# A change to a kernel

A Trainium2 kernel in raw Bass. Each change is traced through the code before it is run; then its result is given, and at the end why.

## The inputs

From the reference program:

~~~python
D_MODEL = 2048
BATCH = 1
SEQ = 512
DEPTH = 1
HEAD_DIM = 128
MIX_WIDTH = D_MODEL
N_RET_HEADS = MIX_WIDTH // HEAD_DIM // 2
N_DIFF_HEADS = MIX_WIDTH // HEAD_DIM // 2
RET_DK = HEAD_DIM
RET_DV = HEAD_DIM
RET_WIDTH = N_RET_HEADS * RET_DV
DIFF_DQK = HEAD_DIM // 2
DIFF_DV = HEAD_DIM
DIFF_WIDTH = N_DIFF_HEADS * DIFF_DV
D_FF = 4 * D_MODEL
RET_CHUNK = 128
Q_BLOCK = 128
ROPE_THETA = 500000.0
RET_THETA = 10000.0
DIFF_ROT_DIM = DIFF_DQK // 4
NORM_EPS = 1e-6
GN_EPS = 1e-5
IN_SPLITS = (RET_WIDTH, RET_WIDTH, RET_WIDTH, RET_WIDTH,
             N_DIFF_HEADS * 2 * DIFF_DQK, N_DIFF_HEADS * 2 * DIFF_DQK, DIFF_WIDTH)
IN_WIDTH = sum(IN_SPLITS)
kernel_name = "hybrid_retention_diffattn_block"
_drawn_inputs = setup_inputs
def setup_inputs(seed: int = 0) -> dict:
    key = jax.random.key(seed)
    ks = jax.random.split(key, 18)
    f32 = jnp.float32
    x = jax.random.normal(ks[0], (BATCH, SEQ, D_MODEL), f32)
    c = jax.random.normal(ks[1], (BATCH, D_MODEL), f32)
    w_ada = jax.random.normal(ks[2], (DEPTH, D_MODEL, 6 * D_MODEL), f32) * (0.5 * D_MODEL ** -0.5)
    b_ada = jax.random.normal(ks[3], (DEPTH, 6 * D_MODEL), f32) * 0.02
    norm1_w = 1.0 + 0.05 * jax.random.normal(ks[4], (DEPTH, D_MODEL), f32)
    norm2_w = 1.0 + 0.05 * jax.random.normal(ks[5], (DEPTH, D_MODEL), f32)
    w_in = jax.random.normal(ks[6], (DEPTH, D_MODEL, IN_WIDTH), f32) * D_MODEL ** -0.5
    ret_gn_w = 1.0 + 0.05 * jax.random.normal(ks[7], (DEPTH, RET_WIDTH), f32)
    diff_lq1 = 0.1 * jax.random.normal(ks[8], (DEPTH, DIFF_DQK), f32)
    diff_lk1 = 0.1 * jax.random.normal(ks[9], (DEPTH, DIFF_DQK), f32)
    diff_lq2 = 0.1 * jax.random.normal(ks[10], (DEPTH, DIFF_DQK), f32)
    diff_lk2 = 0.1 * jax.random.normal(ks[11], (DEPTH, DIFF_DQK), f32)
    diff_subln_w = 1.0 + 0.05 * jax.random.normal(ks[12], (DEPTH, DIFF_WIDTH), f32)
    w_out = jax.random.normal(ks[13], (DEPTH, MIX_WIDTH, D_MODEL), f32) * MIX_WIDTH ** -0.5
    w_mlp1 = jax.random.normal(ks[14], (DEPTH, D_MODEL, D_FF), f32) * D_MODEL ** -0.5
    w_mlp2 = jax.random.normal(ks[15], (DEPTH, D_FF, D_MODEL), f32) * D_FF ** -0.5
    final_norm_w = 1.0 + 0.05 * jax.random.normal(ks[16], (D_MODEL,), f32)
    return {"x": x, "c": c, "w_ada": w_ada, "b_ada": b_ada, "norm1_w": norm1_w,
            "norm2_w": norm2_w, "w_in": w_in, "ret_gn_w": ret_gn_w,
            "diff_lq1": diff_lq1, "diff_lk1": diff_lk1, "diff_lq2": diff_lq2,
            "diff_lk2": diff_lk2, "diff_subln_w": diff_subln_w, "w_out": w_out,
            "w_mlp1": w_mlp1, "w_mlp2": w_mlp2, "final_norm_w": final_norm_w}
def setup_inputs(seed=0):
    import zlib
    import numpy as np
    out = dict(_drawn_inputs(seed))
    spreads = {}
    factors = {'norm1_w': 3.733,
     'ret_gn_w': 8.0,
     'diff_lq1': 5.977,
     'diff_lk1': 64.0,
     'diff_lq2': 64.0,
     'diff_subln_w': 32.2,
     'norm2_w': 8.0,
     'diff_lk2': 8.0}
    for name, (base, spread) in spreads.items():
        noise = np.random.default_rng([zlib.crc32(name.encode()), seed]).standard_normal(out[name].shape)
        drawn = base * np.exp(spread * noise) if base else spread * noise
        out[name] = __import__('jax').numpy.asarray(drawn.astype(out[name].dtype))
    for name, factor in factors.items():
        out[name] = (out[name] * factor).astype(out[name].dtype)
    return out
~~~

## The kernel

This version passes the check below. Parts that the changes do not touch are left out, as marked.

~~~python
from contextlib import ExitStack
import numpy as np
import concourse.bass as bass
from concourse import mybir
F32 = mybir.dt.float32
F32R = mybir.dt.float32r
BF16 = mybir.dt.bfloat16
ALU = mybir.AluOpType
ACT = mybir.ActivationFunctionType
AX_X = mybir.AxisListType.X
P128 = 128
D = 2048
TOK = 512
KT = D // P128
TB = TOK // P128
HD = 128
NRET = 8
NDIF = 8
DQK = HD // 2
FF = 4 * D
HALF = D // 2
NORM_EPS = 1e-6
GN_EPS = 1e-5
LAM_INIT = 0.8 - 0.6
QK_SCALE = float(DQK) ** -0.5
# ... lines 26 to 29 left out
BLOCKS = 8
CHUNK = BLOCKS * P128
NRAW = 4
NW = 2
NADA = 4
NADA_1 = 6
MLP_GROUPS = FF // P128 // BLOCKS
EARLY = 4
FIRST = KT
C_DIF = FIRST + 6 * EARLY + 8 * (NRET - 1 - EARLY)
C_OUT = C_DIF + 6 * NDIF
C_MLP = C_OUT + 2 * KT
PER_GROUP = 4 * BLOCKS
# ... lines 43 to 48 stand in the diff
    return Count(A_RET + 2 * (COLS_6 * (h - 1) if h <= EARLY else C_LAST))
ADA_6 = (0, 1, 1, 2, 0, 1)
ADA_8 = (1,) * 8
ADA_LAST = (0, 1, 1, 2, 0, 0)
COLS_6, COLS_8, COLS_LAST = sum(ADA_6), sum(ADA_8), sum(ADA_LAST)
# ... lines 54 to 57 left out
K_GROUPS = ((0,),) + tuple((k, k + 1) for k in range(1, KT - 1, 2)) + ((KT - 1,),)
GROUP_OF = {k: g for g, ks in enumerate(K_GROUPS) for k in ks}
# ... lines 60 to 62 left out
STRIP = [0, 512, 896, 1152]
STRIPS = 1280
ROWS = [0, 128, 384, 768]
V_B1, V_B, V_N1, V_N2, V_FIN, V_HEAD = 0, 32, 96, 112, 128, 144
N_VEC = 160
class Count:
    def __init__(self, base, *terms):
        self.base, self.terms = base, terms
    def __add__(self, n):
        return Count(self.base + n, *self.terms)
    def value(self, per=1, add=0):
        total = self.base // per + add
        for factor, register in self.terms:
            assert factor % per == 0
            total = (factor // per) * register + total
        return total
    def place(self, ring):
        assert all(factor % ring == 0 for factor, _ in self.terms)
        return self.base % ring
    def above(self, n):
        return bool(self.terms) or self.base >= n
# ... lines 84 to 99 left out
def block_kernel(nc, x_t, c, ada, weights, vecs, lams, rot, decay, ident_in, mask_in, out):
    with ExitStack() as ctx:
        def sb(name, shape, dt=F32):
            return ctx.enter_context(nc.sbuf_tensor(name, shape, dt))
        def sem(name):
            return ctx.enter_context(nc.semaphore(name))
        raw = sb("raw", [P128, NRAW, CHUNK])
        w_hi = sb("w_hi", [P128, NW, CHUNK], F32R)
        w_lo = sb("w_lo", [P128, NW, CHUNK], F32R)
        act_hi = sb("act_hi", [P128, KT, TOK], F32R)
        act_lo_at = ExitStack()
        act_lo = act_lo_at.enter_context(nc.sbuf_tensor("act_lo", [P128, KT, TOK], F32R))
        act_lo_at.close()
        rows_out = sb("rows_out", [P128, TB, D])
        xy = sb("xy", [P128, KT, TOK])
# ... lines 115 to 119 left out
        ident = ident_r[:].bitcast(F32)
        ln_shift = sb("ln_shift", [P128, 1])
        minus_half = sb("minus_half", [P128, TB])
        mod1 = sb("mod1", [P128, KT, 2])
        modr = sb("modr", [P128, 4, KT])
        amul = sb("amul", [P128, 2, KT])
# ... lines 126 to 129 left out
        tok_v = sb("tok_v", [P128, TB])
        tok_r = sb("tok_r", [P128, TB])
# ... lines 132 to 143 left out
        sq, sq_head, ve = in_turn([("sq", pair, F32)], [("sq_head", row, F32), ("ve", row, F32)])
        hf, o_sb, sq_hi = in_turn([("hf", pair, F32)], [("o_sb", row, F32), ("sq_hi", row, F32R)])
        _, v_lo, rot_a, rot_b = in_turn([("rot_0", row, F32), ("v_lo", row, F32R)],
                                        [("rot_a", row, F32), ("rot_b", row, F32)])
        ssq, rs0 = in_turn([("ssq", row, F32)], [("rs0", row, F32)])
        r_all, rs1 = in_turn([("r_all", row, F32)], [("rs1", row, F32)])
        sq_lo = sb("sq_lo", row, F32R)
        ssq, rs0, r_all, rs1 = ssq[:], rs0[:], r_all[:], rs1[:]
# ... lines 152 to 156 left out
        def sbh(name, shape, dt=F32):
            return heads.enter_context(nc.sbuf_tensor(name, shape, dt))
# ... lines 159 to 188 left out
        u_hi = sb("u_hi", [P128, BLOCKS, TOK], F32R)
        u_lo = sb("u_lo", [P128, BLOCKS, TOK], F32R)
        relu = sb("relu", [P128, 2, TOK])
        usq = sb("usq", [P128, 2, TOK])
        bank = [ctx.enter_context(nc.psum_tensor(f"bank{i}", [P128, TOK], F32)) for i in range(8)]
        ps_a, ps_b, ps_c, ps_d = bank[4:8]
# ... lines 195 to 199 left out
        x_landed = [sem(f"x_landed{i}") for i in range(KT // 2)]
        hi_ready, lo_ready, chunk_done = sem("hi_ready"), sem("lo_ready"), sem("chunk_done")
        const_ready, setup_ready = sem("const_ready"), sem("setup_ready")
        silu_ready, dot_done = sem("silu_ready"), sem("dot_done")
        mod_summed, mod_ready, scale_ready = sem("mod_summed"), sem("mod_ready"), sem("scale_ready")
        modr_summed, modr_ready = sem("modr_summed"), sem("modr_ready")
        lam_dotted, lam_exped, lam_ready = sem("lam_dotted"), sem("lam_exped"), sem("lam_ready")
        sq_ready, ssq_ready = sem("sq_ready"), sem("ssq_ready")
        mean_done, tok_v_ready, tok_r_ready = sem("mean_done"), sem("tok_v_ready"), sem("tok_r_ready")
        spread_done, r_all_ready = sem("spread_done"), sem("r_all_ready")
        hf_ready, h_ready = sem("hf_ready"), sem("h_ready")
        act_hi_ready, act_ready = sem("act_hi_ready"), sem("act_ready")
        q_read, k_read, q_ready, k_ready = sem("q_read"), sem("k_read"), sem("q_ready"), sem("k_ready")
        v_ready, gate_ready, y_ret_ready = sem("v_ready"), sem("gate_ready"), sem("y_ret_ready")
        v_summed, v_mean_ready = sem("v_summed"), sem("v_mean_ready")
        scores_done, scores2_done, strips_ready = sem("scores_done"), sem("scores2_done"), sem("strips_ready")
        v_turned, v_tok_ready = sem("v_turned"), sem("v_tok_ready")
        o_done, o_ready = sem("o_done"), sem("o_ready")
        sq_head_ready, var_done, ve_ready = sem("sq_head_ready"), sem("var_done"), sem("ve_ready")
        ln_ready, rs0_ready, rs_ready = sem("ln_ready"), sem("rs0_ready"), sem("rs_ready")
        newton, half_ready, turned = sem("newton"), sem("half_ready"), sem("turned")
        rotated_hi, rotated = sem("rotated_hi"), sem("rotated")
        wide_read = sem("wide_read")
        v_hi_ready, sq_lo_ready = sem("v_hi_ready"), sem("sq_lo_ready")
        y_part_ready, y_dif_ready, root_gated = sem("y_part_ready"), sem("y_dif_ready"), sem("root_gated")
        top_ready, ntop_ready, prob_ready = sem("top_ready"), sem("ntop_ready"), sem("prob_ready")
        top2_ready, ntop2_ready, prob2_ready = sem("top2_ready"), sem("ntop2_ready"), sem("prob2_ready")
        rtotal_ready, r_first_ready = sem("rtotal_ready"), sem("r_first_ready")
# ... lines 228 to 233 stand in the diff
        block = ctx.enter_context(nc.Block())
        @block.sync
        def _(sp):
            def load_raw(s):
                r = s.place(NRAW)
                before = s + -NRAW
                if not s.terms and before.base in WHOLE:
                    sp.wait_ge(chunk_done, before.base + 1)
# ... lines 242 to 244 left out
            def load_ada(a):
                r = ada_place(a)[0]
                ring = NADA if a.above(A_RET) else NADA_1
                if a.above(ring):
                    sp.wait_ge(dot_done, a.value(1, 1 - ring))
                sp.dma_start(ada_at(r), ada[a.value()]).then_inc(ada_landed[r], 16)
            def load_phase(h, s0, slots):
                part = 0
# ... lines 253 to 281 left out
            for s in range(C_OUT, C_MLP):
                if C_OUT + 4 <= s < C_OUT + 12:
                    p = s - C_OUT - 4
                    sp.wait_ge(act_ready, KT + 2 * p + 2)
                    sp.dma_start(xy[:, 2 * p:2 * p + 2], x_t[:, 2 * p:2 * p + 2]).then_inc(x_landed[p], 16)
                load_raw(Count(s))
                m = (s - C_OUT - 4) // 2
                if s % 2 == C_OUT % 2 and 4 <= m < 12:
                    for a in range(4):
                        load_ada(Count(A_RET + 2 * C_GATE2 + 4 * (m - 4) + a))
            with sp.Fori(0, (N_CHUNKS - C_MLP) // 4) as i:
                for j in range(4):
                    load_raw(Count(C_MLP + j, (4, i)))
            for tb in range(TB):
                if tb < 3:
                    sp.wait_ge(scaled_v, tb + 1)
                else:
                    sp.wait_ge(scaled_s, 1)
                sp.dma_start(out[tb * P128:(tb + 1) * P128, :], rows_out[:, tb]).then_inc(out_written, 16)
# ... lines 301 to 325 stand in the diff
                pe.wait_ge(h_ready, WHOLE.index(k) + 1)
                for i in range(BLOCKS):
                    mm = pe.matmul(bank[i][:], raw[:, k % NRAW, i * P128:(i + 1) * P128], xy[:, k],
# ... lines 329 to 349 stand in the diff
                return pe.matmul(acc, stationary[1], moving[0], start=False, stop=stop)
            def exact_turn(acc, hi, lo):
                pe.matmul(acc, hi, ident_r[:], start=True, stop=False)
                return pe.matmul(acc, lo, ident_r[:], start=False, stop=True)
            def ret_scores(hp):
                pe.wait_ge(q_ready, hp + 1)
                pe.wait_ge(k_ready, hp + 1)
                for jb, (acc, at) in enumerate([(ps_a, 0), (ps_b, 0), (ps_c, 0), (ps_c, 256)]):
                    n = TOK - jb * P128
                    keys = slice(jb * P128, (jb + 1) * P128)
                    mm = exact_product(acc[:, at:at + n], (k_hi[:, keys], k_lo[:, keys]),
                                       (q_hi[:, jb * P128:], q_lo[:, jb * P128:]))
                mm.then_inc(scores_done, 1)
            def dif_scores(hp, blocks, done):
                for ib, banks, at in blocks:
                    n = (ib + 1) * P128
                    queries = slice(ib * P128, (ib + 1) * P128)
                    for i, (q, k) in enumerate(((q_hi, k_hi), (q_hi, k_lo), (q_lo, k_hi))):
                        for comp, acc in enumerate(banks):
                            rows = slice(comp * DQK, (comp + 1) * DQK)
                            mm = pe.matmul(acc[:, at:at + n], q[rows, queries], k[rows, 0:n], start=i == 0, stop=i == 2)
                mm.then_inc(done, 1)
# ... lines 372 to 379 left out
            def turn_v(hp):
                pe.wait_ge(v_ready, hp + 1)
                for tb in range(TB):
                    tokens = slice(tb * P128, (tb + 1) * P128)
                    mm = exact_turn(ps_d[:, tokens], v_hi[:, tokens], v_lo[:, tokens])
                mm.then_inc(v_turned, 1)
            def turn_diff(hp):
                pe.wait_ge(diff_ready, hp - NRET + 1)
                for jb, (acc, at) in enumerate([(ps_a, 0), (ps_b, 0), (ps_c, 0), (ps_c, 256)]):
                    for ib in range(jb, TB):
                        to = at + (ib - jb) * P128
                        mm = pe.transpose(acc[:, to:to + P128],
                                          prob[:, 0, ROWS[ib] + jb * P128:ROWS[ib] + (jb + 1) * P128], ident)
                mm.then_inc(diff_turned, 1)
            def head_out(hp):
                pe.wait_ge(strips_ready, hp + 1)
                pe.wait_ge(v_tok_ready, hp + 1)
                for jb in range(TB):
                    mm = pe.matmul(ps_a[:, jb * P128:], v_tok[:, jb], strips[:, STRIP[jb]:STRIP[jb] + TOK - jb * P128],
                                   start=(jb == 0), stop=(jb == TB - 1), skip_group_check=True)
                mm.then_inc(o_done, 1)
# ... lines 401 to 409 left out
            def project(h, s0, slots, stage):
                for j in range(slots):
                    late = j == 0 and stage is ret_stage
# ... lines 413 to 415 left out
                        pe.wait_ge((q_read, k_read, v_ready, gate_ready)[j // 2], h)
                    tile_chunk(s0 + j, j // 2, j % 2)
                    if late:
                        if isinstance(h, int) and h == 1:
# ... lines 420 to 426 stand in the diff
                    whole_chunk(k)
                else:
                    first_chunk(k)
            pe.wait_ge(setup_ready, 2)
            pe.wait_ge(act_ready, KT)
            for h in range(1, EARLY + 1):
                project(h, Count(FIRST + 6 * (h - 1)), 6, ret_stage)
            with pe.Fori(EARLY + 1, NRET) as h:
# ... lines 435 to 437 left out
            with pe.Fori(0, 3) as i:
                for e in range(2):
                    project(2 * i + (NRET + 2 + e), Count(C_DIF + 12 + 6 * e, (12, i)), 6, dif_stage)
            for j in range(8):
                if j in dif_stage:
                    dif_stage[j](NRET + NDIF - 1)
                if j == 0:
# ... lines 445 to 456 stand in the diff
                for half in range(2):
# ... lines 458 to 464 stand in the diff
                    for t in range(4):
                        up_tile(g, t, q, Count(s0.base + 2 * t, *s0.terms, (8, q)))
            def down_group(g, s0):
                with pe.Fori(0, 4) as q:
                    for t in range(4):
# ... lines 470 to 476 stand in the diff
            down_group(0, Count(C_MLP + 16))
            with pe.Fori(1, MLP_GROUPS - 1) as g:
                up_group(g, Count(C_MLP, (PER_GROUP, g)))
                down_group(g, Count(C_MLP + 16, (PER_GROUP, g)))
            g = MLP_GROUPS - 1
            s0 = Count(C_MLP + PER_GROUP * g)
            up_group(g, s0)
            def turn_tile(m):
# ... lines 485 to 487 left out
                for tb in range(TB):
                    mm = pe.transpose(bank[4 + m % 2][:, tb * P128:(tb + 1) * P128],
                                      hf[:, m % 2, tb * P128:(tb + 1) * P128], ident)
                mm.then_inc(z_turned, 1)
            for m in range(KT):
                down_tile(g, m % 4, m // 4, s0 + (16 + m), m == 0)
                if m >= 1:
# ... lines 495 to 501 stand in the diff
                r, w = s.place(NRAW), w_place(s)
                act.wait_ge(raw_landed[r], 16 * s.value(NRAW, 1))
                before = w_before(s)
                if before is not None:
                    act.wait_ge(chunk_done, before)
# ... lines 507 to 524 stand in the diff
                to = xy[:, NRET + h] if isinstance(h, int) else xy[:, bass.ds(h + NRET, 1)].squeeze(1)
                nc.scalar.activation(to, source[:], ACT.Silu).then_inc(gate_ready, 1)
            def take_v(h, s_end):
                act.wait_ge(chunk_done, s_end.value())
                nc.scalar.activation(v_hi[:], bank[2][:], ACT.Copy).then_inc(v_hi_ready, 1)
            def round_rotated(n, to):
                act.wait_ge(rotated, n)
                nc.scalar.activation(to[:], rot_a, ACT.Copy).then_inc(rotated_hi, 1)
            def take_v_tok(hp):
                act.wait_ge(v_turned, hp + 1)
                nc.scalar.activation(v_tok[:].rearrange("p a b -> p (a b)"), ps_d[:], ACT.Copy).then_inc(v_tok_ready, 1)
            def centre_v(hp):
                act.wait_ge(v_turned, hp + 1)
                act.wait_ge(v_mean_ready, hp + 1)
                for tb in range(TB):
                    op = nc.scalar.activation(v_tok[:, tb], ps_d[:, tb * P128:(tb + 1) * P128], ACT.Identity,
                                              bias=v_mean[:, tb:tb + 1])
                op.then_inc(v_tok_ready, 1)
            def take_o(hp):
                act.wait_ge(o_done, hp + 1)
                nc.scalar.activation(sq_hi, ps_a[:], ACT.Square, scale=0.5)
                nc.scalar.activation(sq_head, ps_a[:], ACT.Square, scale=0.5).then_inc(sq_head_ready, 1)
                if not isinstance(hp, int) or hp >= 1:
                    act.wait_ge(y_part_ready, hp)
                nc.scalar.activation(o_sb, ps_a[:], ACT.Copy).then_inc(o_ready, 1)
# ... lines 550 to 553 left out
            def second_term(hp):
                act.wait_ge(r_first_ready, hp - NRET + 1)
                for ib in range(TB):
                    cols = slice(ROWS[ib], ROWS[ib] + (ib + 1) * P128)
# ... lines 558 to 565 left out
            def softmax(hp, blocks, ready, done):
                act.wait_ge(ready, hp - NRET + 1)
                for ib, banks, at in blocks:
                    n = (ib + 1) * P128
                    for comp, acc in enumerate(banks):
                        u = 4 * comp + ib
                        e = nc.scalar.activation(prob[:, comp, ROWS[ib]:ROWS[ib] + n], acc[:, at:at + n], ACT.Exp,
                                                 bias=ntop[:, u:u + 1], scale=QK_SCALE, accum_out=total[:, u:u + 1])
# ... lines 574 to 636 left out
            def split_y(k):
# ... lines 638 to 641 left out
                nc.scalar.activation(act_hi[:, k], xy[:, k], ACT.Copy).then_inc(act_hi_ready, 1)
# ... lines 643 to 645 left out
            for j in range(8):
                if j < 7:
                    round_w(Count(C_OUT + j + 1))
                    if j == 6:
                        round_w(Count(C_OUT + 8))
                    for k in Y_SPLITS[j]:
                        split_y(k)
                if j in dif_stage:
                    dif_stage[j](NRET + NDIF - 1)
            round_w(Count(C_OUT + 9))
            for m in range(4):
                square_x(KT + m, (bank_free[m % 4], m // 4 + 1))
# ... lines 658 to 670 stand in the diff
                round_w(Count(C_MLP + j + 1))
            def take_u(g, i, t, s_end):
                n = 8 * g + i
                act.wait_ge(chunk_done, s_end.value())
                if not isinstance(n, int) or n >= 2:
                    act.wait_ge(u_ready, n - 1)
                nc.scalar.activation(relu[:, t % 2], bank[t][:], ACT.Relu).then_inc(relu_ready, 1)
                act.wait_ge(relu_ready, n + 1)
                nc.scalar.activation(u_hi[:, i], relu[:, t % 2], ACT.Square).then_inc(u_hi_ready, 1)
            def up_quad(g, q, s0):
                for t in range(4):
                    for half in range(2):
                        round_w(s0 + (2 * t + half + 1))
# ... lines 684 to 692 left out
            with act.Fori(1, MLP_GROUPS - 1) as g:
                with act.Fori(0, 2) as q:
                    up_quad(g, q, Count(C_MLP, (PER_GROUP, g), (8, q)))
                down_group(Count(C_MLP + 16, (PER_GROUP, g)))
            g = MLP_GROUPS - 1
            s0 = C_MLP + PER_GROUP * g
            with act.Fori(0, 2) as q:
                up_quad(g, q, Count(s0, (8, q)))
            for m in range(KT):
                if m < KT - 1:
                    round_w(Count(s0 + 17 + m))
                square_x(2 * KT + m, (bank_free[m % 4], 4 + 4 * g + m // 4 + 1))
                if m >= 2:
# ... lines 706 to 712 stand in the diff
        @block.vector
        def _(dve):
            def rest_w(s):
                r, w = s.place(NRAW), w_place(s)
                dve.wait_ge(hi_ready, made(s))
                nc.vector.tensor_tensor(w_lo[:, w], raw[:, r], w_hi[:, w].bitcast(F32), ALU.subtract).then_inc(lo_ready, 1)
            def dot_ada(a, to):
                r, landed = ada_place(a)
                dve.wait_ge(ada_landed[r], 16 * landed)
                half = a.base % 2
                nc.vector.tensor_tensor_reduce(ada_at(r), ada_at(r), silu_c[:, half * HALF:(half + 1) * HALF],
                                               1.0, 0.0, ALU.mult, ALU.add, to).then_inc(dot_done, 1)
            def dots1(k, e):
                dot_ada(Count(4 * k + e), part1[:, k, e // 2, e % 2:e % 2 + 1])
            def modulation1(g):
                ks = slice(K_GROUPS[g][0], K_GROUPS[g][-1] + 1)
                n = len(K_GROUPS[g])
                dve.wait_ge(dot_done, 4 * ks.stop)
                nc.vector.tensor_tensor(sum1[:, 0:n], part1[:, ks, :, 0], part1[:, ks, :, 1], ALU.add).then_inc(mod_summed, 1)
                dve.wait_ge(mod_summed, g + 1)
                bias = vec[:, V_B1 + 2 * ks.start:V_B1 + 2 * ks.stop].rearrange("p (a b) -> p a b", b=2)
                nc.vector.tensor_tensor(mod1[:, ks], sum1[:, 0:n], bias, ALU.add).then_inc(mod_ready, 1)
                dve.wait_ge(mod_ready, g + 1)
                nc.vector.scalar_tensor_tensor(amul[:, 0, ks], mod1[:, ks, 0], 1.0,
                                               vec[:, V_N1 + ks.start:V_N1 + ks.stop], ALU.add, ALU.mult)\
# ... lines 738 to 747 stand in the diff
                    dve.wait_ge(act_ready, 2 * KT + k - 1 if n else SPLIT.index(k - 2) + 1)
                nc.vector.scalar_tensor_tensor(hf[:, k % 2], xy[:, k], amul[:, n, k:k + 1], r_all, ALU.mult, ALU.mult)\
                    .then_inc(hf_ready, 1)
            def modulated_rest(n, k):
                shift = mod1[:, k, 1:2] if n == 0 else modr[:, 1, k:k + 1]
                dve.wait_ge(act_hi_ready, 2 * KT * n + k + 1)
                nc.vector.scalar_tensor_tensor(act_lo[:, k], hf[:, k % 2], shift, act_hi[:, k].bitcast(F32),
                                               ALU.add, ALU.subtract).then_inc(act_ready, 1)
            def whole_rest(k):
# ... lines 757 to 766 stand in the diff
            def rotate(h, src, s_end, read, is_k, dif):
                n = 2 * h + is_k
                dve.wait_ge(chunk_done, s_end.value())
                if is_k:
                    dve.wait_ge(q_ready, h + 1)
# ... lines 772 to 777 left out
                nc.vector.tensor_tensor(rot_a, src[:], cos, ALU.mult)
                if dif:
# ... lines 780 to 782 left out
                    nc.vector.tensor_tensor(rot_b, rot_b, sin, ALU.mult).then_inc(turned, 1)
                    dve.wait_ge(turned, n - 2 * NRET + 1)
                else:
                    nc.vector.tensor_tensor(rot_b[0:64], src[64:128], sin[64:128], ALU.mult)
                    nc.vector.tensor_tensor(rot_b[64:128], src[0:64], sin[0:64], ALU.mult).then_inc(read, 1)
                    dve.wait_ge(read, h + 1)
                nc.vector.tensor_tensor(rot_a, rot_a, rot_b, ALU.add).then_inc(rotated, 1)
# ... lines 790 to 833 left out
            def row_tops(hp, blocks, scores, found, ready):
# ... lines 835 to 844 left out
                first = blocks[-1][0]
                cols = [t[:].rearrange("p (a b) -> p a b", a=2)[:, :, first:first + 2] for t in (ntop, top)]
# ... lines 847 to 858 left out
            def combine(hp):
                dve.wait_ge(second_ready, hp - NRET + 1)
                for ib in range(TB):
                    cols = slice(ROWS[ib], ROWS[ib] + (ib + 1) * P128)
# ... lines 863 to 873 left out
            def modulation_sum(n, col, width, dots):
# ... lines 875 to 880 left out
                bias = vec[:, bass.ds(col + V_B, width)] if not isinstance(col, int) else vec[:, V_B + col:V_B + col + width]
                nc.vector.tensor_tensor(to, sumr[:, 0:width], bias, ALU.add).then_inc(modr_ready, 1)
            def head_ret(h, s0, slots, dif=False):
                part = 0
# ... lines 885 to 903 left out
                first, end = ada_phase(h), ada_phase(h) + 2 * sum(slots)
# ... lines 905 to 1024 left out
            def residual(part, m, t, s_end):
                dve.wait_ge(chunk_done, s_end.value())
                if isinstance(m, int):
                    to, gate_col = xy[:, m], modr[:, part, m:m + 1]
                else:
                    to, gate_col = xy[:, bass.ds(m, 1)].squeeze(1), modr[:, part, bass.ds(m, 1)]
                nc.vector.scalar_tensor_tensor(to, bank[t][:], gate_col, to, ALU.mult, ALU.add).then_inc(bank_free[t], 1)
            def residual_out(m, s_end):
                dve.wait_ge(x_landed[m // 2], 32)
                residual(0, m, m % 4, s_end)
            for m in range(4):
                residual_out(m, Count(C_OUT + 8))
                if m == 0:
                    rest_w(Count(C_OUT + 9))
# ... lines 1039 to 1047 stand in the diff
                        n = m // 4 - 2
                        modulation_sum(NRET + 1 + n, C_GATE2 + 8 * n, 8, A_RET + 2 * C_GATE2 + 16 * (n + 1))
                    if m < 12:
# ... lines 1051 to 1062 stand in the diff
                    for k in range(2 * j + 2, 2 * j + 4):
                        modulated_rest(1, k)
                rest_w(Count(C_MLP + j + 1))
            def rest_u(g, i, t):
                n = 8 * g + i
                dve.wait_ge(relu_ready, n + 1)
                nc.vector.tensor_tensor(usq[:, t % 2], relu[:, t % 2], relu[:, t % 2], ALU.mult).then_inc(usq_ready, 1)
                dve.wait_ge(usq_ready, n + 1)
                dve.wait_ge(u_hi_ready, n + 1)
                nc.vector.tensor_tensor(u_lo[:, i], usq[:, t % 2], u_hi[:, i].bitcast(F32), ALU.subtract).then_inc(u_ready, 1)
            def up_quad(g, q, s0):
                for t in range(4):
                    for half in range(2):
                        rest_w(s0 + (2 * t + half + 1))
                    rest_u(g, 4 * q + t, t)
            def down_group(s0):
                with dve.Fori(0, 4) as q:
                    for t in range(4):
                        done = Count(s0.base + t + 1, *s0.terms, (4, q))
# ... lines 1082 to 1093 left out
            s0 = C_MLP + PER_GROUP * g
            with dve.Fori(0, 2) as q:
                up_quad(g, q, Count(s0, (8, q)))
            def take_tile(m):
                dve.wait_ge(z_turned, m + 1)
                nc.vector.tensor_copy(rows_out[:, :, m * P128:(m + 1) * P128],
                                      bank[4 + m % 2][:].rearrange("p (a b) -> p a b", a=TB)).then_inc(tile_ready, 1)
            for m in range(KT):
                if m < KT - 1:
                    rest_w(Count(s0 + 17 + m))
                residual(3, m, m % 4, Count(s0 + 17 + m))
                if m >= 1:
# ... lines 1106 to 1113 stand in the diff
                nc.vector.tensor_scalar(tile, tile, tok_r[:, tb:tb + 1], None, ALU.mult).then_inc(scaled_v, 1)
        @block.gpsimd
# ... lines 1116 to 1122 stand in the diff
            def rest_q(h):
                rest_rotated(2 * h + 1, q_hi, q_lo, q_ready)
            def rest_k(h):
                rest_rotated(2 * h + 2, k_hi, k_lo, k_ready)
            def square_rest(hp):
                pool.wait_ge(sq_head_ready, hp + 1)
                nc.gpsimd.tensor_tensor(sq_lo, sq_head, sq_hi.bitcast(F32), ALU.subtract).then_inc(sq_lo_ready, 1)
            def refine_root(hp):
                pool.wait_ge(rs0_ready, hp + 1)
                nc.gpsimd.tensor_tensor(rs1, ve, rs0, ALU.mult).then_inc(newton, 1)
                pool.wait_ge(newton, 3 * hp + 1)
                nc.gpsimd.tensor_tensor(rs1, rs1, rs0, ALU.mult).then_inc(newton, 1)
                pool.wait_ge(newton, 3 * hp + 2)
                nc.gpsimd.tensor_scalar(rs1, rs1, -0.5, 1.5, ALU.mult, ALU.add).then_inc(newton, 1)
                pool.wait_ge(newton, 3 * hp + 3)
                nc.gpsimd.tensor_tensor(rs1, rs1, rs0, ALU.mult).then_inc(rs_ready, 1)
            nc.gpsimd.memset(ln_shift[:], 0.5 * float(np.log(LN_SCALE))).then_inc(half_ready, 1)
            nc.gpsimd.memset(minus_half[:], -0.5).then_inc(half_ready, 1)
# ... lines 1141 to 1150 left out
                rest_q(h)
                square_rest(h - 1)
                rest_k(h)
                refine_root(h - 1)
            square_rest(NRET + NDIF - 1)
# ... lines 1156 to 1161 stand in the diff
def tile_chunks(blocks, ms):
    n_k = blocks.shape[0]
    b = blocks[:, ms].reshape(n_k // BLOCKS, BLOCKS, len(ms), P128, P128)
    return b.transpose(2, 0, 3, 1, 4).reshape(-1, P128, CHUNK)
def first_chunks(blocks, ms):
# ... lines 1167 to 1170 left out
def weight_chunks(w_in, w_out, w1, w2):
    b_in, b_out, b_up, b_down = (blocks_of(w) for w in (w_in, w_out, w1, w2))
    first = [0, NRET, 2 * NRET] + [3 * NRET + h for h in range(EARLY + 1)]
# ... lines 1174 to 1182 left out
def ada_rows(w_ada):
    cols = w_ada.T.reshape(6, KT, P128, 2, HALF).transpose(0, 1, 3, 2, 4)
    first = np.stack([cols[1], cols[0]], axis=1).reshape(-1, P128, HALF)
# ... lines 1186 to 1241 left out
~~~

## The check

Each version is built for the chip and then run in the instruction-level simulator with its race detector on. The run must end, and the outputs must be finite and agree with the reference within bounds. A version can fail by a data race, a semaphore race, a deadlock, NaN or inf, wrong values, a read of memory that it has not written, or a refusal by the build. The simulator fills memory that was never written with NaN and refuses most reads of bytes that still belong to an earlier tile.

## Change 1, to the kernel above

~~~diff
--- before.py
+++ after.py
@@ -43,6 +43,16 @@
 N_CHUNKS = C_MLP + PER_GROUP * MLP_GROUPS
 A_RET = 4 * KT
 N_ADA = 12 * KT
+NORM_BLOCKS = ((0, 1, 2, 3), (0, 1), (2, 3), (0, 1, 2, 3))
+NORM_SQUARES = (KT, 2 * KT, 2 * KT + 1, 3 * KT + 1)
+def norm_tokens(n):
+    return slice(NORM_BLOCKS[n - 1][0] * P128, (NORM_BLOCKS[n - 1][-1] + 1) * P128)
+def norm_columns(n):
+    return slice(NORM_BLOCKS[n - 1][0], NORM_BLOCKS[n - 1][-1] + 1)
+def half_tokens(part):
+    return slice(part * TOK // 2, (part + 1) * TOK // 2)
+def squares(m):
+    return m + (1 if m >= 2 * KT else 0)
 def ada_phase(h):
     if not isinstance(h, int):
         return Count(A_RET + 2 * (C_LOOP - COLS_8 * (EARLY + 1)), (2 * COLS_8, h))
@@ -228,6 +238,8 @@
         second_ready, diff_ready, diff_turned = sem("second_ready"), sem("diff_ready"), sem("diff_turned")
         bank_free = [sem(f"bank_free{i}") for i in range(4)]
         relu_ready, u_hi_ready, usq_ready, u_ready = sem("relu_ready"), sem("u_hi_ready"), sem("usq_ready"), sem("u_ready")
+        tile_half_done, x_last_ready = sem("tile_half_done"), sem("x_last_ready")
+        hf_half_ready, act_hi_half_ready, act_half_ready = sem("hf_half_ready"), sem("act_hi_half_ready"), sem("act_half_ready")
         z_ready, z_turned, tile_ready = sem("z_ready"), sem("z_turned"), sem("tile_ready")
         scaled_v, scaled_s = sem("scaled_v"), sem("scaled_s")
         out_written = sem("out_written")
@@ -301,25 +313,26 @@
             sp.wait_ge(out_written, 16 * TB)
         @block.tensor
         def _(pe):
-            def split_products(pairs, s):
+            def split_products(pairs, s, done=chunk_done):
                 w = w_place(s)
                 pe.wait_ge(hi_ready, made(s))
                 for i, acc, hi, lo, first, _, ready in pairs:
                     if ready is not None:
                         pe.wait_ge(*ready)
                     stationary = w_hi[:, w, i * P128:(i + 1) * P128]
-                    pe.matmul(acc[:], stationary, hi, start=first, stop=False)
-                    pe.matmul(acc[:], stationary, lo, start=False, stop=False)
+                    pe.matmul(acc, stationary, hi, start=first, stop=False)
+                    pe.matmul(acc, stationary, lo, start=False, stop=False)
                 pe.wait_ge(lo_ready, made(s))
                 for i, acc, hi, _, _, last, _ in pairs:
-                    mm = pe.matmul(acc[:], w_lo[:, w, i * P128:(i + 1) * P128], hi, start=False, stop=last)
-                mm.then_inc(chunk_done, 1)
+                    mm = pe.matmul(acc, w_lo[:, w, i * P128:(i + 1) * P128], hi, start=False, stop=last)
+                if done is not None:
+                    mm.then_inc(done, 1)
             def tile_chunk(s, b, half):
-                split_products([(i, bank[b], act_hi[:, 8 * half + i], act_lo[:, 8 * half + i],
+                split_products([(i, bank[b][:], act_hi[:, 8 * half + i], act_lo[:, 8 * half + i],
                                  half == 0 and i == 0, half == 1 and i == BLOCKS - 1, None)
                                 for i in range(BLOCKS)], s)
             def first_chunk(k):
-                split_products([(i, bank[i], act_hi[:, k], act_lo[:, k], k == 0, k == KT - 1,
+                split_products([(i, bank[i][:], act_hi[:, k], act_lo[:, k], k == 0, k == KT - 1,
                                  (act_ready, SPLIT.index(k) + 1) if i == 0 else None) for i in range(BLOCKS)], Count(k))
             def whole_chunk(k):
                 pe.wait_ge(raw_landed[k % NRAW], 16 * (k // NRAW + 1))
@@ -329,21 +342,32 @@
                                    start=k == 0, stop=k == KT - 1)
                 mm.then_inc(chunk_done, 1)
             def quad_chunk(s, j, ready0):
-                split_products([(i, bank[i % 4], act_hi[:, 2 * j + i // 4], act_lo[:, 2 * j + i // 4],
+                split_products([(i, bank[i % 4][:], act_hi[:, 2 * j + i // 4], act_lo[:, 2 * j + i // 4],
                                  j == 0 and i < 4, j == 7 and i >= 4,
                                  (act_ready, ready0 + 2 * j + i // 4 + 1) if i % 4 == 0 else None)
                                 for i in range(BLOCKS)], s)
-            def token_scale(n):
-                pe.wait_ge(ssq_ready, [KT, 2 * KT, 3 * KT][n - 1])
-                for tb in range(TB):
+            def tile_part(s, b, half, part, done):
+                cols = half_tokens(part)
+                split_products([(i, bank[b][:, cols], act_hi[:, 8 * half + i, cols], act_lo[:, 8 * half + i, cols],
+                                 half == 0 and i == 0, half == 1 and i == BLOCKS - 1, None)
+                                for i in range(BLOCKS)], s, done)
+            def quad_part(s, j, part, ready, done):
+                cols = half_tokens(part)
+                split_products([(i, bank[i % 4][:, cols], act_hi[:, 2 * j + i // 4, cols], act_lo[:, 2 * j + i // 4, cols],
+                                 part == 0 and j == 0 and i < 4, False,
+                                 (ready[0], ready[1] + 2 * j + i // 4 + 1) if i % 4 == 0 else None)
+                                for i in range(BLOCKS)], s, done)
+            def token_sums(n):
+                pe.wait_ge(ssq_ready, NORM_SQUARES[n - 1])
+                for tb in NORM_BLOCKS[n - 1]:
                     mm = pe.matmul(ps_a[:, tb:tb + 1], ssq[:, tb * P128:(tb + 1) * P128], inv_d[:], start=True, stop=True)
                 mm.then_inc(mean_done, 1)
-                if n < 3:
-                    pe.wait_ge(tok_r_ready, n)
-                    for tb in range(TB):
-                        mm = pe.matmul(ps_b[:, tb * P128:(tb + 1) * P128], tok_r[:, tb:tb + 1].broadcast_to([P128, P128]),
-                                       ident, start=True, stop=True)
-                    mm.then_inc(spread_done, 1)
+            def token_spread(n):
+                pe.wait_ge(tok_r_ready, n)
+                for tb in NORM_BLOCKS[n - 1]:
+                    mm = pe.matmul(ps_b[:, tb * P128:(tb + 1) * P128], tok_r[:, tb:tb + 1].broadcast_to([P128, P128]),
+                                   ident, start=True, stop=True)
+                mm.then_inc(spread_done, 1)
             def exact_product(acc, stationary, moving, start=True, stop=True):
                 pe.matmul(acc, stationary[0], moving[0], start=start, stop=False)
                 pe.matmul(acc, stationary[0], moving[1], start=False, stop=False)
@@ -420,7 +444,8 @@
                             pe.wait_ge(gate_ready, 1 + EARLY)
                         stage[j](h - 1)
             pe.wait_ge(const_ready, 4)
-            token_scale(1)
+            token_sums(1)
+            token_spread(1)
             pe.wait_ge(r_all_ready, 1)
             for k in range(KT):
                 if k in WHOLE:
@@ -445,12 +470,24 @@
                     for s, n in ((q_read, 16), (k_read, 16), (v_ready, 16), (gate_ready, NRET)):
                         pe.wait_ge(s, n)
                 quad_chunk(Count(C_OUT + j), j, KT)
-            with pe.Fori(1, 4) as g:
+            with pe.Fori(1, 3) as g:
                 for t in range(4):
                     pe.wait_ge(bank_free[t], g)
                     for half in range(2):
                         tile_chunk(Count(C_OUT + 2 * t + half, (8, g)), t, half)
-            token_scale(2)
+            for t in range(3):
+                pe.wait_ge(bank_free[t], 3)
+                for half in range(2):
+                    tile_chunk(Count(C_OUT + 24 + 2 * t + half), t, half)
+            pe.wait_ge(bank_free[3], 3)
+            last = C_MLP - 2
+            tile_part(Count(last), 3, 0, 0, None)
+            tile_part(Count(last + 1), 3, 1, 0, tile_half_done)
+            tile_part(Count(last), 7, 0, 1, chunk_done)
+            token_sums(2)
+            tile_part(Count(last + 1), 7, 1, 1, chunk_done)
+            token_spread(2)
+            token_sums(3)
             def up_tile(g, t, q, s):
                 pe.wait_ge(bank_free[t], 4 * g + 4)
                 pe.wait_ge(relu_ready, 8 * g + 4 * q + t - 3)
@@ -458,7 +495,7 @@
                     tile_chunk(s + half, t, half)
             def down_tile(g, t, q, s, first_wait):
                 pe.wait_ge(bank_free[t], 4 * g + 4 + q)
-                split_products([(i, bank[t], u_hi[:, i], u_lo[:, i], i == 0, i == BLOCKS - 1,
+                split_products([(i, bank[t][:], u_hi[:, i], u_lo[:, i], i == 0, i == BLOCKS - 1,
                                  (u_ready, 8 * g + i + 1) if first_wait else None) for i in range(BLOCKS)], s)
             def up_group(g, s0):
                 with pe.Fori(0, 2) as q:
@@ -470,7 +507,12 @@
                         down_tile(g, t, q, Count(s0.base + t, *s0.terms, (4, q)), t == 0)
             for t in range(4):
                 pe.wait_ge(bank_free[t], 4)
-            for j in range(8):
+            quad_part(Count(C_MLP), 0, 0, (act_half_ready, 0), None)
+            token_spread(3)
+            quad_part(Count(C_MLP + 1), 1, 0, (act_half_ready, 0), None)
+            for j in range(2):
+                quad_part(Count(C_MLP + j), j, 1, (act_ready, 2 * KT), chunk_done)
+            for j in range(2, 8):
                 quad_chunk(Count(C_MLP + j), j, 2 * KT)
             for t in range(4):
                 up_tile(0, t, 1, Count(C_MLP + 8 + 2 * t))
@@ -495,7 +537,7 @@
                     turn_tile(m - 1)
             turn_tile(KT - 1)
             pe.wait_ge(tile_ready, KT - 1)
-            token_scale(3)
+            token_sums(4)
         @block.scalar
         def _(act):
             def round_w(s):
@@ -507,18 +549,30 @@
                 nc.scalar.activation(w_hi[:, w], raw[:, r], ACT.Copy).then_inc(hi_ready, 1)
             def spread(n):
                 act.wait_ge(spread_done, n)
-                nc.scalar.activation(r_all, ps_b[:], ACT.Copy).then_inc(r_all_ready, 1)
+                cols = norm_tokens(n)
+                nc.scalar.activation(r_all[:, cols], ps_b[:, cols], ACT.Copy).then_inc(r_all_ready, 1)
             def modulated_hi(n, k):
                 act.wait_ge(hf_ready, KT * n + k + 1)
                 shift = mod1[:, k, 1:2] if n == 0 else modr[:, 1, k:k + 1]
                 if n == 0 and k in WHOLE:
                     nc.scalar.activation(xy[:, k], hf[:, k % 2], ACT.Identity, bias=shift).then_inc(h_ready, 1)
                 nc.scalar.activation(act_hi[:, k], hf[:, k % 2], ACT.Identity, bias=shift).then_inc(act_hi_ready, 1)
+            def modulated_hi_part(k, part):
+                cols = half_tokens(part)
+                act.wait_ge(*((hf_half_ready, k + 1) if part == 0 else (hf_ready, KT + k + 1)))
+                nc.scalar.activation(act_hi[:, k, cols], hf[:, k % 2, cols], ACT.Identity, bias=modr[:, 1, k:k + 1])\
+                    .then_inc(act_hi_half_ready if part == 0 else act_hi_ready, 1)
+            def square_part(part):
+                m = 2 * KT - 1
+                cols = half_tokens(part)
+                act.wait_ge(*((bank_free[3], 4) if part == 0 else (x_last_ready, 1)))
+                act.wait_ge(ssq_ready, m - 1)
+                nc.scalar.activation(sq[:, m % 2, cols], xy[:, KT - 1, cols], ACT.Square).then_inc(sq_ready, 1)
             def square_x(m, x_wait):
                 act.wait_ge(*x_wait)
                 ring = 4 if m < KT else 2
                 if m % KT >= ring:
-                    act.wait_ge(ssq_ready, m - ring + 1)
+                    act.wait_ge(ssq_ready, squares(m) - ring + 1)
                 nc.scalar.activation(square_at(m), xy[:, m % KT], ACT.Square).then_inc(sq_ready, 1)
             def take_gate(h, source, s_end):
                 act.wait_ge(chunk_done, s_end.value())
@@ -658,13 +712,23 @@
             for g in range(1, 4):
                 for t in range(4):
                     for half in range(2 if (g, t) != (1, 0) else 1):
+                        if (g, t, half) == (3, 3, 1):
+                            square_part(0)
                         round_w(Count(C_OUT + 8 * g + 2 * t + half + (1 if (g, t) != (1, 0) else 2)))
                     m = 4 * g + t
-                    square_x(KT + m, (bank_free[m % 4], m // 4 + 1))
+                    if m < KT - 1:
+                        square_x(KT + m, (bank_free[m % 4], m // 4 + 1))
+            square_part(1)
             spread(2)
-            modulated_hi(1, 0)
-            modulated_hi(1, 1)
-            for j in range(8):
+            modulated_hi_part(0, 0)
+            modulated_hi_part(1, 0)
+            round_w(Count(C_MLP + 1))
+            modulated_hi_part(2, 0)
+            modulated_hi_part(3, 0)
+            spread(3)
+            for k in range(4):
+                modulated_hi_part(k, 1)
+            for j in range(1, 8):
                 if j < 7:
                     modulated_hi(1, 2 * j + 2)
                     modulated_hi(1, 2 * j + 3)
@@ -706,7 +770,7 @@
                     act.wait_ge(z_turned, m - 1)
                 nc.scalar.activation(hf[:, m % 2], xy[:, m], ACT.Copy,
                                      scale=vec[:, V_FIN + m:V_FIN + m + 1]).then_inc(z_ready, 1)
-            act.wait_ge(tok_r_ready, 3)
+            act.wait_ge(tok_r_ready, 4)
             act.wait_ge(tile_ready, KT)
             last = rows_out[:, 3]
             nc.scalar.activation(last, last, ACT.Copy, scale=tok_r[:, 3:4]).then_inc(scaled_s, 1)
@@ -738,10 +802,11 @@
                     .then_inc(scale_ready, 1)
             def token_mean(n):
                 dve.wait_ge(mean_done, n)
-                nc.vector.tensor_scalar(tok_v[:], ps_a[:, 0:TB], NORM_EPS, None, ALU.add).then_inc(tok_v_ready, 1)
+                cols = norm_columns(n)
+                nc.vector.tensor_scalar(tok_v[:, cols], ps_a[:, cols], NORM_EPS, None, ALU.add).then_inc(tok_v_ready, 1)
             def normed(n, k):
                 dve.wait_ge(scale_ready, GROUP_OF[k] + 1 if n == 0 else len(K_GROUPS) + 1)
-                dve.wait_ge(r_all_ready, n + 1)
+                dve.wait_ge(r_all_ready, 3 if n else 1)
                 if k >= 2 and n == 0 and k in WHOLE:
                     dve.wait_ge(act_hi_ready, k - 1)
                 elif k >= 2:
@@ -757,10 +822,34 @@
                 dve.wait_ge(h_ready, WHOLE.index(k) + 1)
                 dve.wait_ge(act_hi_ready, k + 1)
                 nc.vector.tensor_tensor(act_lo[:, k], xy[:, k], act_hi[:, k].bitcast(F32), ALU.subtract).then_inc(act_ready, 1)
+            def normed_part(k, part):
+                cols = half_tokens(part)
+                dve.wait_ge(scale_ready, len(K_GROUPS) + 1)
+                dve.wait_ge(r_all_ready, 2 + part)
+                if k >= 2:
+                    dve.wait_ge(*((act_half_ready, k - 1) if part == 0 else (act_ready, 2 * KT + k - 1)))
+                nc.vector.scalar_tensor_tensor(hf[:, k % 2, cols], xy[:, k, cols], amul[:, 1, k:k + 1], r_all[:, cols],
+                                               ALU.mult, ALU.mult).then_inc(hf_half_ready if part == 0 else hf_ready, 1)
+            def modulated_rest_part(k, part):
+                cols = half_tokens(part)
+                dve.wait_ge(*((act_hi_half_ready, k + 1) if part == 0 else (act_hi_ready, 2 * KT + k + 1)))
+                nc.vector.scalar_tensor_tensor(act_lo[:, k, cols], hf[:, k % 2, cols], modr[:, 1, k:k + 1],
+                                               act_hi[:, k, cols].bitcast(F32), ALU.add, ALU.subtract)\
+                    .then_inc(act_half_ready if part == 0 else act_ready, 1)
+            def residual_part(part):
+                m, cols = KT - 1, half_tokens(part)
+                dve.wait_ge(*((tile_half_done, 1) if part == 0 else (chunk_done, C_MLP)))
+                nc.vector.scalar_tensor_tensor(xy[:, m, cols], bank[3 + 4 * part][:, cols], modr[:, 0, m:m + 1], xy[:, m, cols],
+                                               ALU.mult, ALU.add).then_inc(bank_free[3] if part == 0 else x_last_ready, 1)
+            def sum_square_part(part):
+                m, cols = 2 * KT - 1, half_tokens(part)
+                dve.wait_ge(sq_ready, m + 1 + part)
+                dve.wait_ge(ssq_ready, m)
+                nc.vector.tensor_tensor(ssq[:, cols], ssq[:, cols], sq[:, m % 2, cols], ALU.add).then_inc(ssq_ready, 1)
             def sum_square(m):
-                dve.wait_ge(sq_ready, m + 1)
+                dve.wait_ge(sq_ready, squares(m) + 1)
                 if m % KT:
-                    dve.wait_ge(ssq_ready, m)
+                    dve.wait_ge(ssq_ready, squares(m))
                     nc.vector.tensor_tensor(ssq, ssq, square_at(m), ALU.add).then_inc(ssq_ready, 1)
                 else:
                     nc.vector.tensor_copy(ssq, square_at(m)).then_inc(ssq_ready, 1)
@@ -1039,9 +1128,11 @@
                 sum_square(KT + m)
             for g in range(1, 4):
                 for t in range(4):
+                    m = 4 * g + t
+                    if m == KT - 1:
+                        break
                     for half in range(2 if (g, t) != (1, 0) else 1):
                         rest_w(Count(C_OUT + 8 * g + 2 * t + half + (1 if (g, t) != (1, 0) else 2)))
-                    m = 4 * g + t
                     residual_out(m, Count(C_OUT + 2 * m + 2))
                     sum_square(KT + m)
                     if m in (8, 12):
@@ -1051,12 +1142,30 @@
                         for e in range(2):
                             col = 2 * (m - 4) + e
                             modulation_rest(Count(A_RET + 2 * (C_GATE2 + col)), col % 8)
+            rest_w(Count(C_MLP - 1))
+            dve.wait_ge(x_landed[KT // 2 - 1], 32)
+            residual_part(0)
+            sum_square_part(0)
             token_mean(2)
-            for k in range(2):
-                normed(1, k)
-            for k in range(2):
-                modulated_rest(1, k)
-            for j in range(8):
+            rest_w(Count(C_MLP))
+            residual_part(1)
+            sum_square_part(1)
+            normed_part(0, 0)
+            normed_part(1, 0)
+            token_mean(3)
+            modulated_rest_part(0, 0)
+            modulated_rest_part(1, 0)
+            normed_part(2, 0)
+            normed_part(3, 0)
+            modulated_rest_part(2, 0)
+            modulated_rest_part(3, 0)
+            rest_w(Count(C_MLP + 1))
+            for k in range(0, 4, 2):
+                normed_part(k, 1)
+                normed_part(k + 1, 1)
+                modulated_rest_part(k, 1)
+                modulated_rest_part(k + 1, 1)
+            for j in range(1, 8):
                 if j < 7:
                     for k in range(2 * j + 2, 2 * j + 4):
                         normed(1, k)
@@ -1106,8 +1215,8 @@
                     take_tile(m - 1)
                 sum_square(2 * KT + m)
             take_tile(KT - 1)
-            token_mean(3)
-            dve.wait_ge(tok_r_ready, 3)
+            token_mean(4)
+            dve.wait_ge(tok_r_ready, 4)
             dve.wait_ge(tile_ready, KT)
             for tb in range(3):
                 tile = rows_out[:, tb]
@@ -1116,7 +1225,8 @@
         def _(pool):
             def token_root(n):
                 pool.wait_ge(tok_v_ready, n)
-                nc.gpsimd.tensor_tensor(tok_r[:], tok_v[:], minus_half[:], ALU.pow).then_inc(tok_r_ready, 1)
+                cols = norm_columns(n)
+                nc.gpsimd.tensor_tensor(tok_r[:, cols], tok_v[:, cols], minus_half[:, cols], ALU.pow).then_inc(tok_r_ready, 1)
             def rest_rotated(n, to_hi, to_lo, ready):
                 pool.wait_ge(rotated_hi, n)
                 nc.gpsimd.tensor_tensor(to_lo[:], rot_a, to_hi[:].bitcast(F32), ALU.subtract).then_inc(ready, 1)
@@ -1156,6 +1266,7 @@
             refine_root(NRET + NDIF - 1)
             token_root(2)
             token_root(3)
+            token_root(4)
 def blocks_of(w):
     k, m = w.shape
     return w.reshape(k // P128, P128, m // P128, P128).transpose(0, 2, 1, 3)
~~~

### Trace

1. The diff, hunk by hunk.
- Constants: NORM_BLOCKS, NORM_SQUARES = (16, 32, 33, 49), `norm_tokens`, `norm_columns`, `half_tokens`, and `squares(m)`, which adds 1 from m = 32.
- Semaphores: five new ones.
- PE helpers: `split_products` takes APs and an optional `done`. New are `tile_part`, `quad_part`, `token_sums` and `token_spread`.
- PE body: the last w_out tile (m = 15) becomes halves in bank 3 columns 0:256 and bank 7 columns 256:512. The first two MLP chunks run per half. Four norms replace three.
- ACT: partial `spread`, `modulated_hi_part`, `square_part`, new order.
- DVE: partial `token_mean`, `normed_part`, `modulated_rest_part`, `residual_part`, `sum_square_part`, and a `break` at m = 15.
- Pool: partial `token_root`, and a fourth call.

2. Chunk coverage. C_MLP = C_OUT + 32. PE runs `Fori(1, 3)` for chunks C_OUT+8..23, then t = 0..2 for chunks 24..29, then 30 and 31 through `tile_part`. On DVE, m = 14 makes `rest_w` 29 and 30. The break skips m = 15, and `rest_w(Count(C_MLP - 1))` and `rest_w(Count(C_MLP))` supply 31 and 32. ACT's (3,3) trip rounds 31, squares part 0, then rounds 32. The skipped DVE body also held `if m in (8, 12)` and `if m < 12`, neither true at 15. The x_landed[7] wait of 32 is restated. No chunk is lost.

3. Could w slots be overwritten early? Both parts use chunks 30 and 31. Part 0 increments nothing on chunk_done. `tile_part(Count(last), 7, 0, 1, chunk_done)` brings it to C_MLP-1, and the next to C_MLP. Chunk 32 reuses the slot of 30, whose last reader made that first increment. Chunk 33 needs C_MLP. The body of `w_before` is left out, but the counts keep one increment per chunk after its last use. In the MLP, chunk C_MLP is read by part 0 (None) and by part 1 (chunk_done), with the same property.

4. Does the tail deadlock? PE needs hi/lo of 30 and 31, both made before DVE waits in `residual_part(0)`. tile_half_done = 1 lets the residual run and bank_free[3] reach 4. ACT `square_part(0)` makes sq_ready 32, and DVE makes ssq_ready 32. PE meanwhile finishes chunk 30 part 1, then `token_sums(2)` waits for 32 and makes mean_done 2. DVE `token_mean(2)` feeds Pool, which makes tok_r_ready 2. DVE `rest_w(C_MLP)` needs hi 32, which ACT makes after chunk_done C_MLP-1, already given. PE finishes chunk 31 part 1, so chunk_done is C_MLP. `residual_part(1)`, `square_part(1)` (x_last_ready 1) and `sum_square_part(1)` follow, and ssq_ready is 33. Nothing circular here.

5. Square ring. m = 31 uses sq slot 1, last held by m = 29, whose sum gives ssq_ready 30. The wait is `m - 1` = 30. Sums wait for sq_ready 32 and 33. For m = 32, square number 34 is awaited as squares(32)+1 = 34. For m = 34, the ring wait is 35-2+1 = 34, the sum of m = 32. The last sum gives squares(47)+1 = 49, equal to NORM_SQUARES[3].

6. Does ps_a suffer a bank conflict between DVE reading columns 0:2 and PE writing 2:4? `token_sums(3)` waits for ssq_ready 33, incremented by a DVE instruction behind `token_mean(2)`. DVE's queue is strict FIFO. Moreover PE's `token_spread(2)` stands before it and waits for tok_r_ready 2, which Pool gives only after tok_v_ready 2, that is, after that read completed. Closed twice.

7. ps_b: ACT `spread(2)` reads 0:256 and PE `token_spread(3)` writes 256:512 in the same bank. Between them PE ran `quad_part(Count(C_MLP), 0, 0, (act_half_ready, 0), None)`, which waits for act_half_ready 1 and 2. These follow act_hi_half_ready 1 and 2, incremented by ACT after `spread(2)` in its FIFO. DVE's hf inputs also waited for r_all_ready 2. The write is ordered behind the read.

8. Bank 3 against bank 7. While DVE reads bank 3, PE writes bank 7. While DVE reads bank 7, PE goes to ps_b, and later to ps_a and then banks 0..3. Bank 7's earlier head readers feed y, on which the output projection waits. Later transposes use only banks 4 and 5, so no wait on x_last_ready is missing on PE.

9. act_hi/act_lo WAR. Part 0 of the new activation overwrites columns that w_out products read. ACT's `spread(2)` waits for spread_done 2, and `token_spread(2)` follows all four `tile_part` calls on PE, whose matmuls complete in program order. Every act_hi write stands behind that, and act_lo behind act_hi.

10. hf ring and counts. Part 0, k = 2 waits for act_half_ready 1 and k = 3 for 2. Each follows both readers of the slot. Part 1, k = 2 waits for act_ready 33, which is k = 0 part 1, since act_ready stood at 32. ACT waits for hf_ready 17..20. Full `normed(1, 4)` waits for 35, which is k = 2 part 1. Part 0 of that slot was read by ACT before `modulated_rest_part(2, 0)`, earlier on DVE. r_all_ready is 2 and 3 for the parts and 3 for full tiles. `spread(3)` writes only 256:512 while part 0 reads 0:256.

11. MLP start interplay. PE `quad_part(C_MLP+1, 1, 0)` needs act_half 3 and 4 and lo of C_MLP+1. DVE issues `rest_w(C_MLP + 1)` before part 1 work, and ACT rounded it before its k = 2. ACT's `spread(3)` needs `token_spread(3)`, which needs `token_mean(3)` (through Pool's tok_r_ready 3), whose mean_done 3 comes before PE's quads, and which stands behind PE's first quad, which needs act_half_ready 1 and 2, both made before `spread(3)`'s result is used. Then k = 0..3 part 1 satisfy act_ready 33..36. The j = 1 trip supplies k = 4, 5 and chunk C_MLP+2, whose slot frees with `quad_part` j = 0 part 1. Trips 2..7 keep the old pattern. This completes.

12. Accumulation bits. Part 0, j = 0, i < 4 has start=True on columns 0:256 of banks 0..3. Part 1 never starts. Would columns 256:512 add onto the old w_out sums? The Trainium skill's PSUM page says a starting matmul clears the bits of the whole 2 KiB bank over its quadrants, not only its own columns. The first part 1 product therefore overwrites and the following ones add. No later start strikes banks 0..3 before chunk 7. Had part 1 started, it would have cleared part 0's bits; it does not.

13. That group shape, continued on columns it never named, has no `skip_group_check=True`, unlike `head_out`. Whether a check objects is not shown by the printed lines. It remains a residual risk rather than a finding.

14. Same-engine reads. DVE's second-half residual is read by `normed(1, 15)` only after sq_ready 33, which followed x_last_ready. Pool's pow has matching two-column operands. `token_mean(4)` and `token_root(4)` cover all four columns. Final waits are tok_r_ready 4. ssq halves are disjoint from PE's reads. New operands are SBUF on Pool and one PSUM input on DVE, all legal.

15. Weighing. No race, cycle or miscount follows from the printed lines. The riskiest new access is the unstarted second half of banks 0..3, closed by `part == 0 and j == 0 and i < 4` with the bank-wide clear. Next is the ps_b write beside `spread(2)`, closed by the act_half_ready wait. The forecast is a pass, with the group check the main doubt.

Verdict before the run: it passes the check (chance of passing: 77 in 100).

### Result

The version passed the check. It also gave the right result on a Trainium2 chip.

## Why change 1 passed

A near version failed with a data race:

~~~text
PsumBankConflict: PSUM bank conflict (core 0): DVE READ(bank3) and the earlier PE WRITE(bank3) both use PSUM bank 3, partitions 0-31, and nothing orders them: the earlier instruction is PE instruction #3947 and engine DVE is only synchronized with PE instructions through #3928.
Prior Instruction I-3850 :  PE Matmult out=[dt.float32@bank3_set+256:[[512, 128], [1, 256]]] in=[dt.float32r@act_hi_set+1280:[[8192, 128], [1, 256]], dt.float32r@w_lo_set+256:[[2048, 128], [1, 128]]] start_tensor_calc=False stop_tensor_calc=False tile_size=(128, 128) tile_position=(0, 0) 
[cut]
~~~

From that version to this one (the hunks that bear on the fault; 2 others are left out):

~~~diff
--- before.py
+++ after.py
@@ -484,7 +484,7 @@
             tile_part(Count(last), 3, 0, 0, None)
             tile_part(Count(last + 1), 3, 1, 0, tile_half_done)
-            tile_part(Count(last), 3, 0, 1, chunk_done)
+            tile_part(Count(last), 7, 0, 1, chunk_done)
             token_sums(2)
-            tile_part(Count(last + 1), 3, 1, 1, chunk_done)
+            tile_part(Count(last + 1), 7, 1, 1, chunk_done)
             token_spread(2)
             token_sums(3)
@@ -566,5 +566,5 @@
                 m = 2 * KT - 1
                 cols = half_tokens(part)
-                act.wait_ge(*((x_half_ready, 1) if part == 0 else (bank_free[3], 4)))
+                act.wait_ge(*((bank_free[3], 4) if part == 0 else (x_last_ready, 1)))
                 act.wait_ge(ssq_ready, m - 1)
                 nc.scalar.activation(sq[:, m % 2, cols], xy[:, KT - 1, cols], ACT.Square).then_inc(sq_ready, 1)
@@ -840,6 +840,6 @@
                 m, cols = KT - 1, half_tokens(part)
                 dve.wait_ge(*((tile_half_done, 1) if part == 0 else (chunk_done, C_MLP)))
-                nc.vector.scalar_tensor_tensor(xy[:, m, cols], bank[3][:, cols], modr[:, 0, m:m + 1], xy[:, m, cols],
-                                               ALU.mult, ALU.add).then_inc(x_half_ready if part == 0 else bank_free[3], 1)
+                nc.vector.scalar_tensor_tensor(xy[:, m, cols], bank[3 + 4 * part][:, cols], modr[:, 0, m:m + 1], xy[:, m, cols],
+                                               ALU.mult, ALU.add).then_inc(bank_free[3] if part == 0 else x_last_ready, 1)
             def sum_square_part(part):
                 m, cols = 2 * KT - 1, half_tokens(part)
~~~

The easiest place to break is the split last w_out tile. DVE starts `residual_part(0)` on `tile_half_done`, while PE goes straight on to the second half of the tokens. Disjoint columns do not help: the Trainium skill's PSUM page says two engines collide per bank and 32-partition quadrant, even at disjoint columns. Here `tile_part(Count(last), 7, 0, 1, chunk_done)` and `bank[3 + 4 * part]` put the second half in bank 7. PE re-enters bank 3 only after `bank_free[3]` reaches 4, which `residual_part(0)` now increments.

The near version kept both halves in bank 3. Its message names a PE write at `bank3_set+256`, with moving operand `act_hi_set+1280` (k = 2, second half) and `w_lo_set+256`. That fits `tile_part(Count(last), 3, 0, 1, chunk_done)`. DVE was synchronized with PE only through #3928, while the write is #3947. The message prints no DVE operand, but the numbers identify the reader as `residual_part(0)`. The named write is the 19th matmul of its `split_products` call (16 on `w_hi`, then the third on `w_lo`). Number 3928 is then the last matmul of the call before it, the one that increments `tile_half_done`, on which `residual_part(0)` waits.

The other main risk is the unstarted half of banks 0 to 3. One start clears the bits of the whole bank over its quadrants, so `part == 0 and j == 0 and i < 4` lets part 1 overwrite first and then add. The near version's message does not test that line.

The trace in hindsight. The forecast was right. Step 8 decides the point on which the near version failed: DVE reads bank 3 while PE writes bank 7. It does not quote the `bank_free[3]` wait of 4 that keeps `quad_part` out of bank 3 until the read ends; step 4 has that count. Step 12 closes the accumulation bits correctly. Step 3 rested partly on the left-out body of `w_before`, and step 8's remark on bank 7's earlier head readers partly on left-out lines. The result settles step 13's doubt: the check accepted the group continued on columns that its start never named. The pass on the chip agrees with the bank-wide clear in step 12.

To carry over. When a PSUM tile is split so that one engine drains the first part while PE fills the next, check that the parts lie in different banks (or quadrants), and that PE re-enters the drained bank only behind a wait that follows from the drain's completion (here on the drain's own increment); disjoint columns of one bank are not enough.
